# A change to a kernel

A Trainium2 kernel in Tile for eight cores. Each change is traced through the code before it is run; then its result is given, and at the end why.

## The inputs

From the reference program:

~~~python
D_MODEL = 1024
BATCH = 1
SEQ = 2048
DEPTH = 1
GLA_HEADS = 4
GLA_VAL_WIDTH = D_MODEL // 2
GLA_DV = GLA_VAL_WIDTH // GLA_HEADS
GLA_DK = GLA_DV // 2
GLA_KEY_WIDTH = GLA_HEADS * GLA_DK
GLA_GATE_RANK = 16
GLA_TAU = 16.0
GLA_CHUNK = 64
ATT_WIDTH = D_MODEL - GLA_VAL_WIDTH
ATT_HEAD_DIM = 64
ATT_HEADS = ATT_WIDTH // ATT_HEAD_DIM
ROT_DIM = ATT_HEAD_DIM // 4
ROPE_THETA = 500000.0
DILATED_PATTERNS = ((128, 1), (512, 4), (2048, 16))
MIX_WIDTH = GLA_VAL_WIDTH + ATT_WIDTH
IN_WIDTH = 2 * GLA_KEY_WIDTH + 2 * GLA_VAL_WIDTH + 2 * GLA_GATE_RANK + 3 * ATT_WIDTH
MOE_GROUPS = 4
MOE_EXPERTS_PER_GROUP = 8
MOE_N_EXPERTS = MOE_GROUPS * MOE_EXPERTS_PER_GROUP
MOE_TOP_K = 2
MOE_D_FF = D_MODEL // 2
MOE_BLOCK = 128
EPS = 1e-6
NEG_INF = -1e30
kernel_name = 'hybrid_gla_dilated_attn_hier_moe'
_drawn_inputs = setup_float32
def setup_float32(seed: int = 0) -> dict:
    key = jax.random.key(0)
    ks = jax.random.split(key, 18)
    def nrm(k, shape, scale):
        return jax.random.normal(k, shape, jnp.float32) * scale
    return {
        'x': nrm(ks[0], (BATCH, SEQ, D_MODEL), 1.0),
        'norm1_w': 1.0 + nrm(ks[1], (DEPTH, D_MODEL), 0.02),
        'w_in': nrm(ks[2], (DEPTH, D_MODEL, IN_WIDTH), D_MODEL ** -0.5),
        'gla_fwd_gate_w': nrm(ks[3], (DEPTH, GLA_GATE_RANK, GLA_KEY_WIDTH), GLA_GATE_RANK ** -0.5),
        'gla_fwd_gate_b': nrm(ks[4], (DEPTH, GLA_KEY_WIDTH), 0.1),
        'gla_bwd_gate_w': nrm(ks[5], (DEPTH, GLA_GATE_RANK, GLA_KEY_WIDTH), GLA_GATE_RANK ** -0.5),
        'gla_bwd_gate_b': nrm(ks[6], (DEPTH, GLA_KEY_WIDTH), 0.1),
        'gla_norm_w': 1.0 + nrm(ks[7], (DEPTH, GLA_DV), 0.02),
        'w_out': nrm(ks[8], (DEPTH, MIX_WIDTH, D_MODEL), MIX_WIDTH ** -0.5),
        'norm2_w': 1.0 + nrm(ks[9], (DEPTH, D_MODEL), 0.02),
        'router_group_w': nrm(ks[10], (DEPTH, D_MODEL, MOE_GROUPS), D_MODEL ** -0.5),
        'router_group_b': nrm(ks[11], (DEPTH, MOE_GROUPS), 0.01),
        'router_expert_w': nrm(ks[12], (DEPTH, MOE_GROUPS, D_MODEL, MOE_EXPERTS_PER_GROUP), D_MODEL ** -0.5),
        'router_expert_b': nrm(ks[13], (DEPTH, MOE_GROUPS, MOE_EXPERTS_PER_GROUP), 0.01),
        'expert_w_gate': nrm(ks[14], (DEPTH, MOE_N_EXPERTS, D_MODEL, MOE_D_FF), D_MODEL ** -0.5),
        'expert_w_up': nrm(ks[15], (DEPTH, MOE_N_EXPERTS, D_MODEL, MOE_D_FF), D_MODEL ** -0.5),
        'expert_w_down': nrm(ks[16], (DEPTH, MOE_N_EXPERTS, MOE_D_FF, D_MODEL), MOE_D_FF ** -0.5),
        'final_norm_w': 1.0 + nrm(ks[17], (D_MODEL,), 0.02),
    }
def setup_float32(seed=0):
    import zlib
    import numpy as np
    out = dict(_drawn_inputs(seed))
    spreads = {}
    factors = {'router_group_b': 4.781, 'router_expert_b': 3.526, 'final_norm_w': 2.877}
    for name, (base, spread) in spreads.items():
        noise = np.random.default_rng([zlib.crc32(name.encode()), seed]).standard_normal(out[name].shape)
        drawn = base * np.exp(spread * noise) if base else spread * noise
        out[name] = __import__('jax').numpy.asarray(drawn.astype(out[name].dtype))
    for name, factor in factors.items():
        out[name] = (out[name] * factor).astype(out[name].dtype)
    return out
def setup_inputs():
    return {k: jnp.asarray(v).astype(jnp.bfloat16) for k, v in setup_float32(0).items()}
~~~

## The kernel

This version passes the check below.

~~~python
from contextlib import ExitStack
import numpy as np
import concourse.bass as bass
from concourse import mybir
from concourse.libnrt import PhysicalAddress, get_dma_mask_from_physical, logical_to_physical_core_id
G = [list(range(8))]
AF = mybir.ActivationFunctionType
OP = mybir.AluOpType
AX = mybir.AxisListType
BF = mybir.dt.bfloat16
F32 = mybir.dt.float32
U32 = mybir.dt.uint32
I32 = mybir.dt.int32
SYNC = mybir.DependencyClass.Sync
DATA = mybir.DependencyReason.DATA
CAP = 100
CELL = 64
def input_shard_spec():
    ax = ("core_a", "core_b", "hbm")
    s = (None, ax, None, None)
    return {"x": (None, ax, None), "expert_w_gate": s, "expert_w_up": s, "expert_w_down": s}
def _bf16_consts():
    p = np.arange(128)[:, None]
    q = np.arange(128)[None, :]
    c = {}
    c["trif"] = (p <= q).astype(np.float32) - (p <= 63)
    c["trib"] = (p >= q).astype(np.float32) - (p >= 64)
    ex = np.zeros((128, 4))
    ex[:, 0] = (np.arange(128) <= 63)
    ex[:, 1] = (np.arange(128) > 63)
    ex[:, 2] = (np.arange(128) >= 64)
    ex[:, 3] = (np.arange(128) < 64)
    c["ex"] = ex
    c["maskf"] = (p <= q)
    c["maskb"] = (p >= q)
    w = np.arange(256)[None, :]
    c["band"] = ((w - p) >= 0) & ((w - p) <= 128)
    c["ustrict"] = (p < q)
    c["ones"] = np.ones((128, 128))
    c["iota"] = np.broadcast_to(np.arange(CAP)[None, :], (128, CAP))
    v = np.zeros((128, 8, 4, 4))
    v[:, :, :, 0] = np.arange(8)[None, :, None]
    v[:, :, :, 1] = np.arange(128)[:, None, None]
    v[:, :, :, 3] = 1.0
    c["vals0"] = v.reshape(128, -1)
    c["vals1"] = v.reshape(128, -1)
    return c
def _f32_consts():
    c = {}
    half = 8
    inv = 500000.0 ** (-(np.arange(0, 16, 2, dtype=np.float32) / 16.0))
    t = np.arange(16)[None, :, None] * 128 + np.arange(128)[:, None, None]
    ang = t.astype(np.float32) * inv[None, None, :].astype(np.float32)
    c["cos"] = np.cos(ang).reshape(128, -1)
    c["sin"] = np.sin(ang).reshape(128, -1)
    r = np.ones((128, 4, 8))
    r[:, :, 0] = 0
    c["reset"] = r.reshape(128, -1)
    c["eps"] = np.full((128, 1), 1e-6)
    c["iota8"] = np.broadcast_to(np.arange(8)[None, :], (128, 8))
    c["mhalf"] = np.full((128, 2), -0.5)
    c["mln8"] = np.full((128, 1), -np.log(8.0))
    return c
def _blob(nc, pool, consts, dt, name, eng, npdt):
    n = sum(v.shape[1] for v in consts.values())
    arr = np.concatenate([np.asarray(v, dtype=np.float32) for v in consts.values()], axis=1)
    dram = nc.inline_tensor(np.ascontiguousarray(arr.astype(npdt)), name=name + "_tab")
    t = pool.tile([128, n], dt, name=name)
    eng.dma_start(out=t[:], in_=dram[:, :])
    out, o = {}, 0
    for k, v in consts.items():
        out[k] = t[:, o:o + v.shape[1]]
        o += v.shape[1]
    return out
def kernel(tc, ins, outs):
    import ml_dtypes
    nc = tc.nc
    V, S, P, T, SP = nc.vector, nc.scalar, nc.gpsimd, nc.tensor, nc.sync
    st = ExitStack()
    per = st.enter_context(tc.sbuf_pool(name="per", bufs=1))
    dp = st.enter_context(tc.tile_pool(name="dram", bufs=1, space=bass.MemoryType.DRAM))
    pid = SP.partition_id()
    x = ins["x"][0]
    idt = nc.inline_tensor(np.eye(128).astype(ml_dtypes.bfloat16), name="ident_tab")
    ident = per.tile([128, 128], BF, name="ident")
    mh = per.tile([128, 8], F32, name="mh")
    P.memset(mh[:], -0.5)
    zr = per.tile([128, 512], BF, name="zr")
    V.memset(zr[:], 0.0)
    h_ = per.tile([128, 2, 1024], F32, name="h")
    MRa = per.tile([64, 8, 256], BF, name="MRa")
    wo = per.tile([128, 4, 1024], BF, name="wo")
    qs = ExitStack()
    Q = qs.enter_context(tc.sbuf_pool(name="q", bufs=1))
    MX = Q.tile([128, 2048], BF, name="MX")
    MRg_ = Q.tile([64, 8, 256], BF, name="MRg")
    MRg = MRg_[:]
    MG = Q.tile([128, 4, 256], BF, name="MG")
    wog = Q.tile([128, 4, 1024], BF, name="wog")
    gs = ExitStack()
    GP = gs.enter_context(tc.sbuf_pool(name="g", bufs=1))
    us = ExitStack()
    U = us.enter_context(tc.sbuf_pool(name="u", bufs=1))
    ps_stack = ExitStack()
    ps = ps_stack.enter_context(tc.psum_pool(name="ps", bufs=2))
    psx_ = ExitStack()
    psx = psx_.enter_context(tc.psum_pool(name="psx", bufs=3))
    def nosync(a, b):
        tc.add_manual_dep(a.ins, b.ins.name, mybir.DependencyInfo(mybir.DependencyClass.NoSync, DATA), reason="order")
    xo = Q.tile([128, 2, 1024], BF, name="xo")
    SP.dma_start(out=xo[:], in_=x.rearrange("(t p) d -> p t d", p=128))
    SP.dma_start(out=ident[:], in_=idt[:, :])
    n1 = per.tile([128, 8], BF, name="n1")
    SP.dma_start(out=n1[:], in_=ins["norm1_w"][0].rearrange("(p k) -> p k", k=8))
    for i in range(8):
        wu = ps.tile([128, 512], F32, name="wu", tag="mm")
        T.matmul(wu[:], lhsT=zr[:, 0:128], rhs=zr[:], start=True, stop=True)
    n1f = per.tile([128, 8], F32, name="n1f")
    V.tensor_copy(n1f[:], n1[:])
    ss = per.tile([128, 2], F32, name="ss")
    msg = U.tile([128, 2, 1026], BF, name="msg")
    uall = []
    for t in range(2):
        jk = U.tile([128, 1024], BF, name="junk")
        S.activation(jk[:], xo[:, t], AF.Square, accum_out=ss[:, t:t + 1])
        V.tensor_copy(msg[:, t, 1024:1025], ss[:, t:t + 1])
        V.tensor_tensor(msg[:, t, 1025:1026], ss[:, t:t + 1], msg[:, t, 1024:1025], op=OP.subtract)
        pt = psx.tile([128, 8, 128], BF, name="pt", tag="mx")
        xk = xo[:, t].rearrange("p (d k) -> p k d", k=8)
        for k in range(8):
            T.transpose(pt[:, k, :], xk[:, k, :], ident[:])
        V.tensor_tensor(msg[:, t, 0:1024].rearrange("p (k f) -> p k f", k=8), pt[:],
                        n1f[:].unsqueeze(2).to_broadcast([128, 8, 128]), op=OP.mult)
        ua = U.tile([128, 8, 1026], BF, name=f"uall{t}")
        uall.append(ua)
        with tc.collective(replica_groups=G, shared_outs=[ua[:]], sems=1) as cc:
            (rs,) = cc.sems
            inc = cc.remote_dma_broadcast_einops(ua[:], msg[:, t], remote_sem=rs, repeat="R p f -> S p R f")
            cc.wait_inc(rs, inc, acquire=[ua[:]])
    for i in range(24):
        wu = ps.tile([128, 512], F32, name="wu", tag="mm")
        T.matmul(wu[:], lhsT=zr[:, 0:128], rhs=zr[:], start=True, stop=True)
    rstd = per.tile([128, 2], F32, name="rstd")
    win = U.tile([128, 8, 416], BF, name="win")
    wv = ins["w_in"][0].rearrange("(p k) c -> p k c", k=8)
    hh = (pid // 2) * 64
    for dst, src, n in ((0, pid * 64 + 1568, 64), (64, pid * 64 + 2080, 64), (128, pid * 64 + 2592, 64),
                        (192, 1536, 32), (288, hh, 64), (352, hh + 256, 64), (224, pid * 64 + 512, 64)):
        sl = slice(src, src + n) if isinstance(src, int) else bass.ds(src, n)
        SP.dma_start(out=win[:, :, dst:dst + n], in_=wv[:, :, sl])
    cf = _blob(nc, per, _f32_consts(), F32, "cf", SP, np.float32)
    GW = per.tile([128, 128], BF, name="GW")
    P.memset(GW[:], 0.0)
    SP.dma_start(out=GW[64:80, 0:64], in_=ins["gla_fwd_gate_w"][0][:, bass.ds(hh, 64)])
    SP.dma_start(out=GW[80:96, 64:128], in_=ins["gla_bwd_gate_w"][0][:, bass.ds(hh, 64)])
    SP.dma_start(out=GW[96:97, 0:64], in_=ins["gla_fwd_gate_b"][:, bass.ds(hh, 64)])
    SP.dma_start(out=GW[96:97, 64:128], in_=ins["gla_bwd_gate_b"][:, bass.ds(hh, 64)])
    cb = _blob(nc, per, _bf16_consts(), BF, "cb", SP, ml_dtypes.bfloat16)
    cb["ident"] = ident[:]
    wg = U.tile([128, 8, 512], BF, name="wgate")
    SP.dma_start(out=wg[:], in_=wv[:, :, 1024:1536])
    gnw = per.tile([128, 1], BF, name="gnw")
    SP.dma_start(out=gnw[:], in_=ins["gla_norm_w"][0].rearrange("(p o) -> p o", o=1))
    ebt = nc.inline_tensor(np.arange(32, dtype=np.float32).reshape(8, 4), name="ebase_tab")
    ebase = per.tile([128, 4], F32, name="ebase")
    SP.dma_start(out=ebase[:], in_=ebt[bass.ds(pid, 1), :].to_broadcast([128, 4]))
    rw = per.tile([128, 8, 36], BF, name="rw")
    rwe = per.tile([128, 4, 8, 8], BF, name="rwe")
    rwg = per.tile([128, 8, 4], BF, name="rwg")
    SP.dma_start(out=rwe[:], in_=ins["router_expert_w"][0].rearrange("g (p k) e -> p g k e", k=8))
    SP.dma_start(out=rwg[:], in_=ins["router_group_w"][0].rearrange("(p k) g -> p k g", k=8))
    rb = per.tile([128, 36], BF, name="rb")
    SP.dma_start(out=rb[:, 0:4], in_=ins["router_group_b"][:, :].to_broadcast([128, 4]))
    SP.dma_start(out=rb[:, 4:36], in_=ins["router_expert_b"][:, :, :].rearrange("a g e -> a (g e)").to_broadcast([128, 32]))
    n2 = per.tile([128, 1024], BF, name="n2")
    SP.dma_start(out=n2[:], in_=ins["norm2_w"][:, :].to_broadcast([128, 1024]))
    fw = per.tile([128, 1024], BF, name="fw")
    SP.dma_start(out=fw[:], in_=ins["final_norm_w"][:].unsqueeze(0).to_broadcast([128, 1024]))
    RSv = per.tile([128, 2, 8], F32, name="RSv")
    stg = [dp.tile([8 * CELL, 1024], BF, name=f"stg{t}") for t in range(2)]
    dv = dp.tile([2048, 64], BF, name="dv")
    N = Q.tile([128, 16, 416], BF, name="N")
    QA = Q.tile([64, 2, 2048], BF, name="QA")
    QV = Q.tile([128, 2048], BF, name="QV")
    QG = Q.tile([128, 2, 2048], BF, name="QG")
    P.memset(QV[96:128, :], 0.0)
    P.memset(QV[96:97, :], 1.0)
    zt = U.tile([128, 1024], BF, name="zt")
    P.memset(zt[:], 0.0)
    VP = [GP.tile([128, 16, 128], BF, name=f"VP{i}") for i in range(3)]
    for i in range(3):
        P.memset(VP[i][:, :, 0:64], 1.0)
    cosv = cf["cos"].rearrange("p (t f) -> p t f", f=8)
    sinv = cf["sin"].rearrange("p (t f) -> p t f", f=8)
    eb = GP.tile([128, 2048], BF, name="eb")
    ei = GP.tile([128, 2048], BF, name="ei")
    AF_ = [GP.tile([128, 16, 128], BF, name=f"a{d}") for d in range(2)]
    em = GP.tile([128, 16, 2], F32, name="em")
    KV = GP.tile([128, 64, 16], F32, name="KV")
    sgw = Q.tile([64, 8, 256], BF, name="sgw")
    def tiles(g):
        n0 = 8 * (g % 2) + g // 2
        return slice(n0, n0 + 7, 2)
    def rtiles(g):
        n0 = 9 - 8 * (g % 2) - g // 2
        return slice(n0, n0 + 7, 2)
    def stage_a(g):
        t, r0 = g // 2, 4 * (g % 2)
        if r0 == 0:
            V.tensor_tensor(RSv[:, t], uall[t][:, :, 1024], uall[t][:, :, 1025], op=OP.add)
            V.tensor_scalar(RSv[:, t], RSv[:, t], 1.0 / 1024, 1e-6, op0=OP.mult, op1=OP.add)
            P.tensor_tensor(out=RSv[:, t], in0=RSv[:, t], in1=mh[:], op=OP.pow)
        for r in range(r0, r0 + 4):
            tt = 2 * r + t
            pn = psx.tile([128, 416], F32, name="pn", tag="mx")
            for k in range(8):
                T.matmul(pn[:], lhsT=uall[t][:, r, 128 * k:128 * k + 128], rhs=win[:, k, :], start=(k == 0), stop=(k == 7))
            if r % 2:
                S.activation(N[:, tt, :], pn[:], AF.Copy, scale=RSv[:, t, r:r + 1])
            else:
                V.tensor_scalar_mul(N[:, tt, :], pn[:], RSv[:, t, r:r + 1])
    def stage_b(g):
        tl = tiles(g)
        tn = list(range(16))[tl]
        qv = QV[:].rearrange("p (t f) -> p t f", t=16)
        qg = QG[:].rearrange("p i (t f) -> p i t f", t=16)
        qa = QA[:].rearrange("p i (t f) -> p i t f", t=16)
        SP.dma_start(out=dv[:].rearrange("(t p) d -> p t d", p=128)[:, tl], in_=N[:, tl, 128:192])
        qk = N[:, tl, 0:128].rearrange("p t (b c) -> p t b c", b=2)
        a1, a2 = qk[:, :, :, 0:8], qk[:, :, :, 8:16]
        cs = cosv[:, tl].unsqueeze(2).to_broadcast([128, 4, 2, 8])
        sn = sinv[:, tl].unsqueeze(2).to_broadcast([128, 4, 2, 8])
        rr = [Q.tile([128, 4, 2, 8], F32, name=f"r{i}") for i in range(4)]
        V.tensor_tensor(rr[0][:], a1, cs, op=OP.mult)
        V.tensor_tensor(rr[1][:], a2, sn, op=OP.mult)
        V.tensor_tensor(rr[2][:], a2, cs, op=OP.mult)
        V.tensor_tensor(rr[3][:], a1, sn, op=OP.mult)
        V.tensor_tensor(a1, rr[0][:], rr[1][:], op=OP.subtract)
        V.tensor_tensor(a2, rr[2][:], rr[3][:], op=OP.add)
        nd = Q.tile([128, 4, 2, 2, 64], BF, name="nd")
        for i in range(2):
            P.tensor_copy(out=nd[:, :, i], in_=N[:, tl, 288 + 64 * i:352 + 64 * i].unsqueeze(2).to_broadcast([128, 4, 2, 64]))
        pv = ps.tile([128, 4, 128], BF, name="pv", tag="at")
        for j in range(4):
            T.transpose(pv[:, j, :], N[:, tn[j], 128:256], ident[:])
        S.copy(qv[0:96, tl], pv[0:96])
        pg = ps.tile([128, 2, 4, 128], BF, name="pg2", tag="at")
        for i in range(2):
            for j in range(4):
                T.transpose(pg[:, i, j, :], nd[:, j, i].rearrange("p a b -> p (a b)"), ident[:])
        S.copy(qg[:, :, tl], pg[:])
        pa = ps.tile([64, 2, 4, 128], BF, name="pa2", tag="at")
        for i in range(2):
            for j in range(4):
                T.transpose(pa[:, i, j, :], N[:, tn[j], 64 * i:64 * i + 64], ident[:])
        V.tensor_copy(qa[:, :, tl], pa[:])
    def gates():
        V.tensor_scalar(ss[:], ss[:], 1.0 / 1024, 1e-6, op0=OP.mult, op1=OP.add)
        P.tensor_tensor(out=rstd[:], in0=ss[:], in1=mh[:, 0:2], op=OP.pow)
        gn = U.tile([128, 2, 512], BF, name="gn")
        for t in range(2):
            pg = psx.tile([128, 512], F32, name="pg", tag="mx")
            for k in range(8):
                T.matmul(pg[:], lhsT=msg[:, t, 128 * k:128 * k + 128], rhs=wg[:, k, :], start=(k == 0), stop=(k == 7))
            a = S.activation(gn[:, t], pg[:], AF.Silu, scale=rstd[:, t:t + 1])
        pre = S.preload_act_table_set("natural_log_exp_and_others")
        nosync(pre, a)
        gnf = per.tile([128, 1], F32, name="gnf")
        V.tensor_copy(gnf[:], gnw[:])
        pt = psx.tile([128, 4, 2, 128], BF, name="pt", tag="mx")
        for t in range(2):
            for h in range(4):
                T.transpose(pt[:, h, t, :], gn[:, t, 128 * h:128 * h + 128], ident[:])
        sgv = sgw[:].rearrange("p (h i) f -> p h i f", i=2)
        for i in range(2):
            hs = slice(64 * i, 64 * i + 64)
            V.tensor_scalar_mul(sgv[:, :, i, :], pt[hs].rearrange("p h t f -> p h (t f)"), gnf[hs])
        return pre
    def act(*a, **k):
        nosync(S.activation(*a, **k), pre)
    def stage_c(g):
        tl, rv = tiles(g), rtiles(g)
        tn = list(range(16))[tl]
        ebv, eiv = (a[:].rearrange("p (t f) -> p t f", t=16)[:, tl] for a in (eb, ei))
        qg = QG[:].rearrange("p i (t f) -> p i t f", t=16)
        pz = ps.tile([128, 4, 128], F32, name="pz", tag="mm")
        for j in range(4):
            n = tn[j]
            T.matmul(pz[:, j, :], lhsT=QV[64:128, 128 * n:128 * n + 128], rhs=GW[64:128, :], start=True, stop=True)
        az = U.tile([128, 4, 128], F32, name="az", bufs=2)
        la = U.tile([128, 4, 128], BF, name="la", bufs=2)
        act(az[:], pz[:], AF.Abs)
        act(az[:], az[:], AF.Exp, scale=-1.0)
        act(az[:], az[:], AF.Ln, bias=1.0)
        V.scalar_tensor_tensor(la[:], pz[:], 0.0, az[:], op0=OP.min, op1=OP.subtract)
        pe = ps.tile([128, 4, 2], F32, name="pe", tag="mm")
        pb = ps.tile([128, 4, 128], F32, name="pb", tag="mm")
        for j in range(4):
            T.matmul(pe[0:64, j, :], lhsT=la[:, j, 0:64], rhs=cb["ex"][:, 0:2], start=True, stop=True)
            T.matmul(pe[64:128, 3 - j, :], lhsT=la[:, j, 64:128], rhs=cb["ex"][:, 2:4], start=True, stop=True)
        for j in range(4):
            T.matmul(pb[0:64, j, :], lhsT=la[:, j, 0:64], rhs=cb["trif"], start=True, stop=True)
            T.matmul(pb[64:128, j, :], lhsT=la[:, j, 64:128], rhs=cb["trib"], start=True, stop=True)
        act(eiv, pb[:], AF.Exp, scale=-1.0 / 16)
        V.tensor_tensor(eiv, eiv, qg[:, 1, tl], op=OP.mult)
        act(em[0:64, tl, :], pe[0:64], AF.Exp, scale=1.0 / 16)
        act(em[64:128, rv, :], pe[64:128], AF.Exp, scale=1.0 / 16)
        act(ebv, pb[:], AF.Exp, scale=1.0 / 16, bias=cf["mln8"])
        V.tensor_tensor(ebv, ebv, qg[:, 0, tl], op=OP.mult)
        for d, mk in ((0, "maskf"), (1, "maskb")):
            pa = psx.tile([128, 4, 128], F32, name="pa", bufs=1)
            for j in range(4):
                nl = slice(128 * tn[j], 128 * tn[j] + 128)
                T.matmul(pa[:, j, :], lhsT=ei[64 * d:64 * d + 64, nl], rhs=eb[64 * d:64 * d + 64, nl],
                         start=True, stop=True)
            V.tensor_tensor(AF_[d][:, tl], pa[:], cb[mk].unsqueeze(1).to_broadcast([128, 4, 128]), op=OP.mult)
        kiT = U.tile([128, 4, 128], BF, name="kiT", bufs=2)
        pk = ps.tile([128, 4, 128], BF, name="pk", tag="mm")
        for j in range(4):
            n = tn[j]
            T.transpose(pk[:, j, :], ei[:, 128 * n:128 * n + 128], ident[:])
        S.copy(kiT[:], pk[:])
        pkv = ps.tile([128, 4, 64], F32, name="pkv", tag="mm")
        for j in range(4):
            n = tn[j]
            T.matmul(pkv[0:64, j, :], lhsT=kiT[:, j, 0:64], rhs=N[:, n, 224:288], start=True, stop=True)
            T.matmul(pkv[64:128, 3 - j, :], lhsT=kiT[:, j, 64:128], rhs=N[:, n, 224:288], start=True, stop=True)
        for h0, s_ in ((0, tl), (64, rv)):
            hs = slice(h0, h0 + 64)
            V.tensor_tensor(KV[hs, :, s_], pkv[hs].rearrange("p j v -> p v j"),
                            em[hs, s_, 1].unsqueeze(1).to_broadcast([64, 64, 4]), op=OP.mult)
    def vclass():
        SP.dma_start(out=VP[2][:, :, 64:128], in_=dv[:].rearrange("(p c) d -> p c d", c=16))
        for c in range(4):
            d = SP.dma_start(out=VP[1][:, 4 * c:4 * c + 4, 64:128],
                             in_=dv[:].rearrange("(b p c) d -> c p b d", b=4, c=4)[c])
        return d
    stage_a(0)
    pre = gates()
    stage_a(1)
    stage_b(0)
    stage_c(0)
    stage_a(2)
    stage_b(1)
    stage_c(1)
    stage_a(3)
    stage_b(2)
    stage_c(2)
    stage_b(3)
    vlast = vclass()
    P.tensor_copy(out=VP[0][:, :, 64:128], in_=N[:, :, 128:192])
    stage_c(3)
    chunks = [vlast, vlast]
    def held(out, in_):
        d = SP.dma_start(out=out, in_=in_)
        tc.add_manual_dep(d.ins, chunks[-2].ins.name, mybir.DependencyInfo(SYNC, DATA), reason="throttle")
        chunks.append(d)
    for t in range(2):
        for i in range(4):
            held(stg[t][128 * i:128 * i + 128, :], zt[:])
    held(wog[:], ins["w_out"][0, 0:512].rearrange("(c p) d -> p c d", p=128))
    held(wo[:], ins["w_out"][0, 512:1024].rearrange("(c p) d -> p c d", p=128))
    P.tensor_copy(out=rw[:, :, 0:4], in_=rwg[:])
    for g in range(4):
        P.tensor_copy(out=rw[:, :, 4 + 8 * g:12 + 8 * g], in_=rwe[:, g])
    us.close()
    psx_.close()
    ws_ = ExitStack()
    WP = ws_.enter_context(tc.sbuf_pool(name="w", bufs=1, side="right", reuse_waits="tile"))
    eg = WP.tile([128, 4, 8, 512], BF, name="eg")
    eu = WP.tile([128, 4, 8, 512], BF, name="eu")
    for e in range(4):
        held(eg[:, e], ins["expert_w_gate"][0, e].rearrange("(p k) f -> p k f", k=8))
        held(eu[:, e], ins["expert_w_up"][0, e].rearrange("(p k) f -> p k f", k=8))
    el = GP.tile([128, 16], F32, name="el")
    V.tensor_tensor(el[:], em[:, :, 0], em[:, :, 1], op=OP.mult)
    V.memset(el[:, 0:1], 0.0)
    SC = KV
    ELB = GP.tile([128, 64, 16], F32, name="ELB", tag="t4")
    S.copy(ELB[:], el[:].unsqueeze(1).to_broadcast([128, 64, 16]))
    V.tensor_tensor_scan(SC[:].rearrange("p a b -> p (a b)"), ELB[:].rearrange("p a b -> p (a b)"),
                         KV[:].rearrange("p a b -> p (a b)"), 0.0, op0=OP.mult, op1=OP.add)
    SM = GP.tile([128, 16, 64], BF, name="SM")
    P.memset(SM[0:64, 0, :], 0.0)
    P.memset(SM[64:128, 15, :], 0.0)
    V.tensor_tensor(SM[0:64, 1:16, :], SC[0:64, :, 0:15].rearrange("p v n -> p n v"),
                    em[0:64, 1:16, 0:1].to_broadcast([64, 15, 64]), op=OP.mult)
    V.tensor_tensor(SM[64:128, 14::-1, :], SC[64:128, :, 0:15].rearrange("p v n -> p n v"),
                    em[64:128, 1:16, 0:1].to_broadcast([64, 15, 64]), op=OP.mult)
    for b in range(4):
        po = ps.tile([64, 4, 128], F32, name="po", tag="mm")
        for j in range(4):
            n = 4 * b + j
            nl = slice(128 * n, 128 * n + 128)
            T.matmul(po[:, j, :], lhsT=N[:, n, 224:288], rhs=AF_[0][:, n, :], start=True, stop=False)
            T.matmul(po[:, j, :], lhsT=N[:, n, 224:288], rhs=AF_[1][:, n, :], start=False, stop=False)
            T.matmul(po[:, j, :], lhsT=SM[:, n, :], rhs=eb[:, nl], start=False, stop=True)
        S.copy(MX[0:64, 512 * b:512 * b + 512], po[:].rearrange("p j f -> p (j f)"))
    with tc.collective(replica_groups=G, shared_outs=[MRg], sems=1) as cc:
        (rs,) = cc.sems
        inc = cc.remote_dma_broadcast_einops(MRg, MX[0:64], remote_sem=rs, rearrange="R p (S f) -> S p R f")
        cc.wait_inc(rs, inc, acquire=[MRg])
    os_ = ExitStack()
    pso = os_.enter_context(tc.psum_pool(name="pso", bufs=1))
    OT = [pso.tile([128, 512], F32, name=f"OT{b}") for b in range(4)]
    for b in range(4):
        T.matmul(OT[b][:], lhsT=zr[:, 0:128], rhs=zr[:], start=True, stop=False, skip_group_check=True)
    KT, QT = QA[:, 1, :], QA[:, 0, :]
    near, mid, far = [], [], []
    for j in range(16):
        lo, hi = max(0, 128 * j - 64), min(2048, 128 * j + 192)
        segs, s = [], lo
        while s < hi:
            e_ = min(hi, (s // 512 + 1) * 512)
            segs.append((s - lo, e_ - s, s // 512, s % 512, 1))
            s = e_
        near.append((KT[:, 128 * j:128 * j + 128], QT[:, lo:hi], hi - lo, lo - (128 * j - 64), VP[0][:, j, :], segs))
    for c in range(4):
        for b in range(4):
            lo, hi = max(0, 128 * b - 64), min(512, 128 * b + 192)
            segs, s = [], lo
            while s < hi:
                e_ = min(hi, (s // 128 + 1) * 128)
                segs.append((s - lo, e_ - s, s // 128, 4 * (s % 128) + c, 4))
                s = e_
            k0 = 512 * b + c
            mid.append((KT[:, k0:k0 + 509:4], QT[:, 4 * lo + c:4 * (hi - 1) + c + 1:4], hi - lo,
                        lo - (128 * b - 64), VP[1][:, 4 * c + b, :], segs))
    for c in range(16):
        segs = [(32 * b, 32, b, c, 16) for b in range(4)]
        far.append((KT[:, c:c + 2033:16], QT[:, c:c + 2033:16], 128, 64, VP[2][:, c, :], segs))
    groups = ([far[i:i + 4] for i in range(0, 16, 4)] + [mid[i:i + 2] for i in range(0, 16, 2)]
              + [near[i:i + 2] for i in range(0, 16, 2)])
    left = [sum(1 for grp in groups for b_ in grp for s in b_[5] if s[2] == b) for b in range(4)]
    for gi, grp in enumerate(groups):
        tot = sum(b_[2] for b_ in grp)
        pS = ps.tile([128, 512], F32, name="pS", tag="at")
        o = 0
        for (k_, q_, n_, m_, v_, segs) in grp:
            T.matmul(pS[:, o:o + n_], lhsT=k_, rhs=q_, start=True, stop=True)
            o += n_
        pt = GP.tile([128, 512], BF, name="pP", bufs=3)
        act(pt[:, 0:tot], pS[:, 0:tot], AF.Exp, scale=0.125)
        if all(b_[2] == 256 for b_ in grp):
            V.tensor_tensor(pt[:].rearrange("p (a f) -> p a f", a=2), pt[:].rearrange("p (a f) -> p a f", a=2),
                            cb["band"].unsqueeze(1).to_broadcast([128, 2, 256]), op=OP.mult)
        elif len(grp) == 4:
            V.tensor_tensor(pt[:].rearrange("p (a f) -> p a f", a=4), pt[:].rearrange("p (a f) -> p a f", a=4),
                            cb["band"][:, 64:192].unsqueeze(1).to_broadcast([128, 4, 128]), op=OP.mult)
        else:
            o = 0
            for (k_, q_, n_, m_, v_, segs) in grp:
                V.tensor_tensor(pt[:, o:o + n_], pt[:, o:o + n_], cb["band"][:, m_:m_ + n_], op=OP.mult)
                o += n_
        o = 0
        for (k_, q_, n_, m_, v_, segs) in grp:
            for (s0, sn_, bk, c0, stp) in segs:
                left[bk] -= 1
                T.matmul(OT[bk][:, c0:c0 + stp * (sn_ - 1) + 1:stp], lhsT=v_, rhs=pt[:, o + s0:o + s0 + sn_],
                         start=False, stop=(left[bk] == 0), skip_group_check=True)
            o += n_
    for b in range(4):
        rc = GP.tile([128, 512], F32, name="rc", bufs=2)
        act(rc[64:128], OT[b][0:64, :], AF.Ln)
        act(rc[64:128], rc[64:128], AF.Exp, scale=-1.0)
        V.tensor_tensor(MX[64:128, 512 * b:512 * b + 512], OT[b][64:128, :], rc[64:128], op=OP.mult)
    sq = GP.tile([64, 8, 256], BF, name="sq", tag="t4")
    V.tensor_tensor(sq[:], MRg, MRg, op=OP.mult)
    V.tensor_tensor(MRg, MRg, sgw[:], op=OP.mult)
    mrv = MRg.rearrange("p (h i) f -> p h i f", i=2)
    for hp in range(2):
        hs = slice(2 * hp, 2 * hp + 2)
        pq = ps.tile([64, 2, 256], F32, name="pq", tag="mm")
        for i in range(2):
            h = 2 * hp + i
            T.matmul(pq[:, i, :], lhsT=cb["ones"][0:64, 0:64], rhs=sq[:, 2 * h, :], start=True, stop=False)
            T.matmul(pq[:, i, :], lhsT=cb["ones"][0:64, 0:64], rhs=sq[:, 2 * h + 1, :], start=False, stop=True)
        gr = GP.tile([64, 2, 256], F32, name="gr")
        V.tensor_scalar(gr[:], pq[:], 1.0 / 128, 1e-6, op0=OP.mult, op1=OP.add)
        act(gr[:], gr[:], AF.Ln)
        grb = GP.tile([64, 2, 256], BF, name="grb")
        act(grb[:], gr[:], AF.Exp, scale=-0.5)
        for i in range(2):
            V.tensor_tensor(MG[64 * i:64 * i + 64, hs], mrv[:, hs, i, :], grb[:], op=OP.mult)
    for t in range(2):
        for c in range(2):
            py = ps.tile([128, 512], F32, name="py", tag="mm")
            for k in range(4):
                T.matmul(py[:], lhsT=MG[:, k, 128 * t:128 * t + 128], rhs=wog[:, k, 512 * c:512 * c + 512],
                         start=(k == 0), stop=(k == 3))
            V.tensor_tensor(h_[:, t, 512 * c:512 * c + 512], py[:], xo[:, t, 512 * c:512 * c + 512], op=OP.add)
    os_.close()
    ps_stack.close()
    with tc.collective(replica_groups=G, shared_outs=[MRa[:]], sems=1) as cc:
        (rs,) = cc.sems
        inc = cc.remote_dma_broadcast_einops(MRa[:], MX[64:128], remote_sem=rs, rearrange="R p (S f) -> S p R f")
        cc.wait_inc(rs, inc, acquire=[MRa[:]])
    gs.close()
    qs.close()
    ps_stack = ExitStack()
    ps = ps_stack.enter_context(tc.psum_pool(name="psn", bufs=4))
    ms_ = ExitStack()
    M = ms_.enter_context(tc.sbuf_pool(name="m", bufs=1, reuse_waits="tile"))
    ps2_ = ms_.enter_context(tc.psum_pool(name="ps2", bufs=2))
    MA = M.tile([128, 4, 256], BF, name="MA")
    u2 = M.tile([128, 2, 1024], BF, name="u2")
    junk = M.tile([128, 1024], BF, name="junk2")
    ed = M.tile([128, 4, 4, 1024], BF, name="ed")
    lg = M.tile([128, 2, 36], F32, name="lg")
    wt = M.tile([128, 2, 2], F32, name="wt")
    ro = M.tile([128, 2, 2], U32, name="ro")
    eid = M.tile([128, 2, 2], F32, name="eid")
    gix = M.tile([128, 2, 4], U32, name="gix")
    six = M.tile([128, 2, 4], U32, name="six")
    RT = [M.tile([128, 8, 2], BF, name=f"RT{t}") for t in range(2)]
    z2 = M.tile([128, 128], BF, name="z2")
    V.memset(z2[:], 0.0)
    u2d = dp.tile([2048, 1024], BF, name="u2d")
    u2v = u2d[:].rearrange("(t r p) d -> t p r d", r=8, t=2)
    rcv = [dp.tile([8 * CELL, 1024], BF, name=f"rcv{t}") for t in range(2)]
    fin0 = dp.tile([8, 128, 1024], BF, name="fin0")
    fin1 = [dp.tile([8, 128, 512], BF, name=f"fin1{c}") for c in range(2)]
    mrv = MRa[:].rearrange("p (h i) f -> p h i f", i=2)
    V.tensor_copy(MA[0:64], mrv[:, :, 0, :])
    V.tensor_copy(MA[64:128], mrv[:, :, 1, :])
    def rnorm(t):
        S.activation(junk[:], h_[:, t], AF.Square, accum_out=ss[:, t:t + 1])
        S.activation(ss[:, t:t + 1], ss[:, t:t + 1], AF.Ln, scale=1.0 / 1024, bias=cf["eps"])
        S.activation(rstd[:, t:t + 1], ss[:, t:t + 1], AF.Exp, scale=-0.5)
    def project(t):
        for c in range(2):
            cl = slice(512 * c, 512 * c + 512)
            py = ps.tile([128, 512], F32, name="py", tag="mm")
            for k in range(4):
                T.matmul(py[:], lhsT=MA[:, k, 128 * t:128 * t + 128], rhs=wo[:, k, cl], start=(k == 0), stop=(k == 3))
            V.tensor_tensor(h_[:, t, cl], py[:], h_[:, t, cl], op=OP.add)
        rnorm(t)
        V.scalar_tensor_tensor(u2[:, t], h_[:, t], rstd[:, t:t + 1], n2[:], op0=OP.mult, op1=OP.mult)
    def share(t):
        with tc.collective(replica_groups=G, shared_outs=[u2v[t]], sems=1) as cc:
            (rs,) = cc.sems
            inc = cc.remote_dma_broadcast_einops(u2v[t], u2[:, t], remote_sem=rs, repeat="R p d -> S p R d")
            cc.wait_inc(rs, inc, acquire=[u2v[t]])
    def route(t, R):
        pt = ps.tile([128, 8, 128], BF, name="pt", tag="mm")
        uk = u2[:, t].rearrange("p (d k) -> p k d", k=8)
        for k in range(8):
            T.transpose(pt[:, k, :], uk[:, k, :], cb["ident"])
        u2T = R.tile([128, 8, 128], BF, name="u2T")
        V.tensor_copy(u2T[:], pt[:])
        pl = ps.tile([128, 36], F32, name="pl", tag="mm")
        for k in range(8):
            T.matmul(pl[:], lhsT=u2T[:, k, :], rhs=rw[:, k, :], start=(k == 0), stop=(k == 7))
        V.tensor_tensor(lg[:, t, :], pl[:], rb[:], op=OP.add)
        glp = R.tile([128, 8], F32, name="glp")
        V.memset(glp[:], -1e30)
        V.tensor_copy(glp[:, 0:4], lg[:, t, 0:4])
        gm = R.tile([128, 8], F32, name="gm")
        gi = R.tile([128, 8], U32, name="gi")
        V.max(out=gm[:], in_=glp[:])
        V.max_index(out=gi[:], in_max=gm[:], in_values=glp[:])
        gf = R.tile([128, 1], F32, name="gf")
        V.tensor_copy(gf[:], gi[:, 0:1])
        ohg = R.tile([128, 4], F32, name="ohg")
        V.tensor_scalar(ohg[:], cf["iota8"][:, 0:4], gf[:], None, op0=OP.is_equal)
        tm = R.tile([128, 4, 8], F32, name="tm")
        V.tensor_tensor(tm[:], lg[:, t, 4:36].rearrange("p (g e) -> p g e", g=4),
                        ohg[:].unsqueeze(2).to_broadcast([128, 4, 8]), op=OP.mult)
        es = R.tile([128, 8], F32, name="es")
        V.tensor_reduce(es[:], tm[:].rearrange("p g e -> p e g"), axis=AX.X, op=OP.add)
        emx = R.tile([128, 8], F32, name="emx")
        eix = R.tile([128, 8], U32, name="eix")
        V.max(out=emx[:], in_=es[:])
        V.max_index(out=eix[:], in_max=emx[:], in_values=es[:])
        e2 = R.tile([128, 2], F32, name="e2")
        V.tensor_copy(e2[:], eix[:, 0:2])
        V.scalar_tensor_tensor(eid[:, t], gf[:].to_broadcast([128, 2]), 8.0, e2[:], op0=OP.mult, op1=OP.add)
        rp = R.tile([128, 2], BF, name="rp")
        V.tensor_copy(rp[:], eid[:, t])
        with tc.collective(replica_groups=G, shared_outs=[RT[t][:]], sems=1) as cc:
            (rs,) = cc.sems
            inc = cc.remote_dma_broadcast_einops(RT[t][:], rp[:], remote_sem=rs, repeat="R p f -> S p R f")
            cc.wait_inc(rs, inc, acquire=[RT[t][:]])
        return gm, emx
    def lists(t, R):
        m2 = R.tile([128, 4, 8, 2], BF, name="m2")
        for e in range(4):
            V.tensor_scalar(m2[:, e], RT[t][:], ebase[:, e:e + 1], None, op0=OP.is_equal)
        mm = R.tile([128, 4, 8], BF, name="mm_")
        V.tensor_tensor(mm[:], m2[:, :, :, 0], m2[:, :, :, 1], op=OP.add)
        mf = mm[:].rearrange("p e r -> p (e r)")
        inc_ = R.tile([128, 32], F32, name="inc_")
        V.tensor_tensor_scan(inc_[:], cf["reset"], mf, 0.0, op0=OP.mult, op1=OP.add)
        exc = R.tile([128, 32], BF, name="exc")
        V.tensor_tensor(exc[:], inc_[:], mf, op=OP.subtract)
        pp = ps.tile([128, 32], F32, name="pp", tag="mm")
        T.matmul(pp[:], lhsT=cb["ustrict"], rhs=mf, start=True, stop=False)
        T.matmul(pp[:], lhsT=cb["ones"], rhs=exc[:], start=False, stop=True)
        posm = R.tile([128, 4, 8], F32, name="posm")
        V.scalar_tensor_tensor(posm[:].rearrange("p e r -> p (e r)"), pp[:], 1.0, mf, op0=OP.add, op1=OP.mult)
        V.tensor_scalar(posm[:], posm[:], -1.0, None, op0=OP.add)
        mt = R.tile([128, 8], BF, name="mt")
        pex = R.tile([128, 4, 8], F32, name="pex")
        V.memset(pex[:, 0], 0.0)
        V.tensor_copy(pex[:, 1], mm[:, 0])
        V.tensor_tensor(pex[:, 2], pex[:, 1], mm[:, 1], op=OP.add)
        V.tensor_tensor(pex[:, 3], pex[:, 2], mm[:, 2], op=OP.add)
        V.tensor_tensor(mt[:], pex[:, 3], mm[:, 3], op=OP.add)
        pj = ps.tile([128, 8], F32, name="pj", tag="mm")
        T.matmul(pj[:], lhsT=cb["ustrict"], rhs=mt[:], start=True, stop=True)
        V.tensor_tensor(pex[:], pex[:], pj[:].unsqueeze(1).to_broadcast([128, 4, 8]), op=OP.add)
        big = R.tile([128, 4, 8], F32, name="big")
        V.tensor_scalar(big[:], pex[:], float(CELL), 4096.0, op0=OP.is_ge, op1=OP.mult)
        vals = cb[f"vals{t}"].rearrange("p (r e v) -> p r e v", e=4, v=4)
        V.tensor_tensor(vals[:, :, :, 2].rearrange("p r e -> p e r"), pex[:], big[:], op=OP.add)
        OH = R.tile([128, 8, 4, CAP], BF, name="OH")
        for r in range(8):
            for e in range(4):
                V.tensor_scalar(OH[:, r, e], cb["iota"], posm[:, e, r:r + 1], None, op0=OP.is_equal)
        pi_ = ps.tile([128, 4, 4], F32, name="pi", tag="mm")
        T.matmul(pi_[:].rearrange("p a b -> p (a b)"), lhsT=z2[:], rhs=z2[:, 0:16], start=True, stop=False,
                 skip_group_check=True)
        for r in range(8):
            for e in range(4):
                T.matmul(pi_[0:CAP, e, :], lhsT=OH[:, r, e, :], rhs=vals[:, r, e, :],
                         start=False, stop=(r == 7), skip_group_check=True)
        xv = R.tile([128, 4, 4], F32, name="xv")
        t1 = R.tile([128, 4], F32, name="t1")
        V.tensor_copy(xv[:], pi_[:])
        V.scalar_tensor_tensor(t1[:], xv[:, :, 0], 128.0, xv[:, :, 1], op0=OP.mult, op1=OP.add)
        V.tensor_scalar(gix[:, t], t1[:], 1024.0 * t, None, op0=OP.add)
        t3 = R.tile([128, 4], F32, name="t3")
        V.scalar_tensor_tensor(t3[:], xv[:, :, 0], float(CELL), xv[:, :, 2], op0=OP.mult, op1=OP.add)
        t2 = R.tile([128, 4], F32, name="t2")
        V.tensor_scalar(t2[:], xv[:, :, 3], -4096.0, 4096.0, op0=OP.mult, op1=OP.add)
        V.tensor_tensor(t3[:], t3[:], t2[:], op=OP.add)
        V.tensor_copy(six[:, t], t3[:])
    def weights(t, R, gm, emx):
        ge = R.tile([128, 4], F32, name="ge")
        V.tensor_scalar(ge[:], lg[:, t, 0:4], gm[:, 0:1], None, op0=OP.subtract)
        Z = R.tile([128, 1], F32, name="Z")
        S.activation(ge[:], ge[:], AF.Exp, accum_out=Z[:])
        ex = R.tile([128, 1], F32, name="ex")
        V.tensor_tensor(ex[:], emx[:, 1:2], emx[:, 0:1], op=OP.subtract)
        xe = S.activation(ex[:], ex[:], AF.Exp)
        V.scalar_tensor_tensor(Z[:], ex[:], 1.0, Z[:], op0=OP.add, op1=OP.mult)
        V.reciprocal(wt[:, t, 0:1], Z[:])
        V.tensor_tensor(wt[:, t, 1:2], wt[:, t, 0:1], ex[:], op=OP.mult)
        ci = R.tile([128, 2], I32, name="ci")
        V.tensor_copy(ci[:], eid[:, t])
        V.tensor_single_scalar(ci[:], ci[:], 2, op=OP.arith_shift_right)
        cr = R.tile([128, 2], F32, name="cr")
        V.tensor_copy(cr[:], ci[:])
        coh = R.tile([128, 2, 8], F32, name="coh")
        V.tensor_tensor(coh[:], cf["iota8"].unsqueeze(1).to_broadcast([128, 2, 8]),
                        cr[:].unsqueeze(2).to_broadcast([128, 2, 8]), op=OP.is_equal)
        cnt = R.tile([128, 8], BF, name="cnt")
        V.tensor_tensor(cnt[:], coh[:, 0], coh[:, 1], op=OP.add)
        pc = ps.tile([128, 8], F32, name="pc", tag="mm")
        T.matmul(pc[:], lhsT=cb["ustrict"], rhs=cnt[:], start=True, stop=True)
        V.tensor_tensor(coh[:], coh[:], pc[:].unsqueeze(1).to_broadcast([128, 2, 8]), op=OP.mult)
        jo = R.tile([128, 2], F32, name="jo")
        V.tensor_reduce(jo[:], coh[:], axis=AX.X, op=OP.add)
        sm_ = R.tile([128, 1], F32, name="sm")
        V.tensor_tensor(sm_[:], cr[:, 0:1], cr[:, 1:2], op=OP.is_equal)
        lt = R.tile([128, 2], F32, name="lt")
        V.tensor_tensor(lt[:, 0:1], eid[:, t, 1:2], eid[:, t, 0:1], op=OP.is_lt)
        V.tensor_tensor(lt[:, 1:2], eid[:, t, 0:1], eid[:, t, 1:2], op=OP.is_lt)
        V.scalar_tensor_tensor(jo[:], lt[:], sm_[:], jo[:], op0=OP.mult, op1=OP.add)
        V.scalar_tensor_tensor(jo[:], cr[:], float(CELL), jo[:], op0=OP.mult, op1=OP.add)
        V.tensor_scalar_min(jo[:], jo[:], float(8 * CELL - 1))
        V.tensor_copy(ro[:, t], jo[:])
        return xe
    rs_ = ExitStack()
    R = rs_.enter_context(tc.sbuf_pool(name="r", bufs=2, reuse_waits="tile"))
    E = rs_.enter_context(tc.sbuf_pool(name="e", bufs=1, reuse_waits="tile"))
    xg = {}
    def fetch(t, e):
        xg[t, e] = E.tile([128, 1024], BF, name="xg", bufs=6)
        P.indirect_dma_start(out=xg[t, e][0:CAP, :], out_offset=None, in_=u2d[:],
                             in_offset=bass.IndirectOffsetOnAxis(ap=gix[0:CAP, t, e:e + 1], axis=0))
    def ffn(t, e):
        xk = xg[t, e][0:CAP].rearrange("p (d k) -> p k d", k=8)
        pt = ps.tile([128, 8, 128], BF, name="pt", tag="mm")
        for k in range(8):
            T.transpose(pt[:, k, 0:CAP], xk[:, k, :], cb["ident"][0:CAP, 0:CAP])
        xT = E.tile([128, 8, CAP], BF, name="xT", bufs=2)
        V.tensor_copy(xT[:], pt[:, :, 0:CAP])
        hT = E.tile([128, 4, CAP], BF, name="hT", bufs=2)
        pgt = ps2_.tile([128, 4, CAP], F32, name="pgt")
        put = ps2_.tile([128, 4, CAP], F32, name="put")
        for W_, pd in ((eg, pgt), (eu, put)):
            for f in range(4):
                for k in range(8):
                    T.matmul(pd[:, f, :], lhsT=W_[:, e, k, 128 * f:128 * f + 128], rhs=xT[:, k, :],
                             start=(k == 0), stop=(k == 7))
        sl_ = E.tile([128, 4, CAP], F32, name="sl", bufs=2)
        nosync(S.activation(sl_[:], pgt[:], AF.Silu), xe)
        V.tensor_tensor(hT[:], put[:], sl_[:], op=OP.mult)
        yb = E.tile([128, 1024], BF, name="yb", bufs=3)
        for c in range(2):
            pd = ps.tile([128, 512], F32, name="pd", tag="mm")
            for f in range(4):
                T.matmul(pd[0:CAP, :], lhsT=hT[:, f, :], rhs=ed[:, e, f, 512 * c:512 * c + 512],
                         start=(f == 0), stop=(f == 3))
            S.copy(yb[0:CAP, 512 * c:512 * c + 512], pd[0:CAP, :])
        P.indirect_dma_start(out=stg[t][:], out_offset=bass.IndirectOffsetOnAxis(ap=six[0:CAP, t, e:e + 1], axis=0),
                             in_=yb[0:CAP, :], in_offset=None, bounds_check=8 * CELL - 1, oob_is_err=False)
    yg = E.tile([128, 2, 2, 1024], BF, name="yg")
    fo = E.tile([128, 2, 1024], BF, name="fo")
    def back(t):
        with tc.collective(replica_groups=G, shared_outs=[rcv[t][:]], sems=1) as cc:
            (rs,) = cc.sems
            inc = cc.remote_dma_broadcast_einops(rcv[t][:].flatten(), stg[t][:].flatten(), remote_sem=rs,
                                                 rearrange="R (S c) -> S (R c)")
            cc.wait_inc(rs, inc, acquire=[rcv[t][:]])
        for a in range(2):
            P.indirect_dma_start(out=yg[:, t, a, :], out_offset=None, in_=rcv[t][:],
                                 in_offset=bass.IndirectOffsetOnAxis(ap=ro[:, t, a:a + 1], axis=0))
    def combine(t):
        for a in range(2):
            V.scalar_tensor_tensor(h_[:, t], yg[:, t, a, :], wt[:, t, a:a + 1], h_[:, t], op0=OP.mult, op1=OP.add)
        S.activation(junk[:], h_[:, t], AF.Square, accum_out=ss[:, t:t + 1])
        V.tensor_scalar(ss[:, t:t + 1], ss[:, t:t + 1], 1.0 / 1024, 1e-6, op0=OP.mult, op1=OP.add)
        P.tensor_tensor(out=rstd[:, t:t + 1], in0=ss[:, t:t + 1], in1=mh[:, 0:1], op=OP.pow)
        for c in range(2):
            cl = slice(512 * c, 512 * c + 512)
            V.scalar_tensor_tensor(fo[:, t, cl], h_[:, t, cl], rstd[:, t:t + 1], fw[:, cl], op0=OP.mult, op1=OP.mult)
    dst = outs[0][0].rearrange("(r t p) d -> t r p d", r=8, t=2)
    for e in range(4):
        held(ed[:, e], ins["expert_w_down"][0, e].rearrange("(k p) d -> p k d", p=128))
    project(0)
    share(0)
    g0 = route(0, R)
    project(1)
    share(1)
    g1 = route(1, R)
    lists(0, R)
    for e in range(4):
        fetch(0, e)
    weights(0, R, *g0)
    xe = weights(1, R, *g1)
    lists(1, R)
    fetch(1, 0)
    for e in range(4):
        ffn(0, e)
        if e < 3:
            fetch(1, e + 1)
    back(0)
    ffn(1, 0)
    ffn(1, 1)
    combine(0)
    with tc.collective(replica_groups=G, shared_outs=[fin0[:]], sems=1) as cc:
        (rs,) = cc.sems
        inc = cc.remote_dma_broadcast_einops(fin0[:].rearrange("r p d -> p r d"), fo[:, 0], remote_sem=rs,
                                             repeat="R p d -> S p R d")
        cc.wait_inc(rs, inc, acquire=[fin0[:]])
    SP.dma_start(out=dst[0], in_=fin0[:])
    ffn(1, 2)
    ffn(1, 3)
    back(1)
    combine(1)
    with tc.collective(replica_groups=G, shared_outs=[fin1[0][:], fin1[1][:]], sems=2) as cc:
        for arm in tc.SwitchCoreId([mybir.EngineType.Pool, mybir.EngineType.SP], n=512):
            rank = arm.logical % 8
            first = arm.logical - rank
            phys = [logical_to_physical_core_id(first + r, arm.node_id_4, trn_type="TRN2") for r in range(8)]
            to = PhysicalAddress.from_phys(phys[0])
            for c in range(2):
                cc.remote_dma(fin1[c][rank], fo[:, 1, 512 * c:512 * c + 512], remote_sem=cc.sems[c], pid=to.pnc,
                              routing_id=arm.pa.rid,
                              dma_engine_mask=get_dma_mask_from_physical(phys[rank], phys[0]))
            if rank == 0:
                got = sum(bin(get_dma_mask_from_physical(p, phys[0])).count("1") for p in phys)
                for c in range(2):
                    cc.wait_inc(cc.sems[c], got, acquire=[fin1[c][:]])
                    SP.dma_start(out=dst[1][:, :, 512 * c:512 * c + 512], in_=fin1[c][:])
    rs_.close()
    ws_.close()
    ms_.close()
    ps_stack.close()
    st.close()
~~~

## The check

Each version is built for the chip and then run in the instruction-level simulator with its race detector on. The run must end, and the outputs must be finite and agree with the reference within bounds. A version can fail by a data race, a semaphore race, a deadlock, NaN or inf, wrong values, a read of memory that it has not written, or a refusal by the build. The simulator fills memory that was never written with NaN and refuses most reads of bytes that still belong to an earlier tile. Tile gives a tile its slot at its first write; tiles of one tag take their slots in the order in which the code first writes them, while other ready work may be reordered; a deadlock over slots is found when the kernel is built.

## Change 1, to the kernel above

~~~diff
--- before.py
+++ after.py
@@ -431,8 +431,36 @@
         far.append((KT[:, c:c + 2033:16], QT[:, c:c + 2033:16], 128, 64, VP[2][:, c, :], segs))
     groups = ([far[i:i + 4] for i in range(0, 16, 4)] + [mid[i:i + 2] for i in range(0, 16, 2)]
               + [near[i:i + 2] for i in range(0, 16, 2)])
+    def gate():
+        sq = GP.tile([64, 8, 256], BF, name="sq", tag="t4")
+        V.tensor_tensor(sq[:], MRg, MRg, op=OP.mult)
+        V.tensor_tensor(MRg, MRg, sgw[:], op=OP.mult)
+        mrv = MRg.rearrange("p (h i) f -> p h i f", i=2)
+        for hp in range(2):
+            hs = slice(2 * hp, 2 * hp + 2)
+            pq = ps.tile([64, 2, 256], F32, name="pq", tag="mm")
+            for i in range(2):
+                h = 2 * hp + i
+                T.matmul(pq[:, i, :], lhsT=cb["ones"][0:64, 0:64], rhs=sq[:, 2 * h, :], start=True, stop=False)
+                T.matmul(pq[:, i, :], lhsT=cb["ones"][0:64, 0:64], rhs=sq[:, 2 * h + 1, :], start=False, stop=True)
+            gr = GP.tile([64, 2, 256], F32, name="gr")
+            V.tensor_scalar(gr[:], pq[:], 1.0 / 128, 1e-6, op0=OP.mult, op1=OP.add)
+            act(gr[:], gr[:], AF.Ln)
+            grb = GP.tile([64, 2, 256], BF, name="grb")
+            act(grb[:], gr[:], AF.Exp, scale=-0.5)
+            for i in range(2):
+                V.tensor_tensor(MG[64 * i:64 * i + 64, hs], mrv[:, hs, i, :], grb[:], op=OP.mult)
+        for t in range(2):
+            for c in range(2):
+                py = ps.tile([128, 512], F32, name="py", tag="mm")
+                for k in range(4):
+                    T.matmul(py[:], lhsT=MG[:, k, 128 * t:128 * t + 128], rhs=wog[:, k, 512 * c:512 * c + 512],
+                             start=(k == 0), stop=(k == 3))
+                V.tensor_tensor(h_[:, t, 512 * c:512 * c + 512], py[:], xo[:, t, 512 * c:512 * c + 512], op=OP.add)
     left = [sum(1 for grp in groups for b_ in grp for s in b_[5] if s[2] == b) for b in range(4)]
     for gi, grp in enumerate(groups):
+        if gi == 12:
+            gate()
         tot = sum(b_[2] for b_ in grp)
         pS = ps.tile([128, 512], F32, name="pS", tag="at")
         o = 0
@@ -464,31 +492,6 @@
         act(rc[64:128], OT[b][0:64, :], AF.Ln)
         act(rc[64:128], rc[64:128], AF.Exp, scale=-1.0)
         V.tensor_tensor(MX[64:128, 512 * b:512 * b + 512], OT[b][64:128, :], rc[64:128], op=OP.mult)
-    sq = GP.tile([64, 8, 256], BF, name="sq", tag="t4")
-    V.tensor_tensor(sq[:], MRg, MRg, op=OP.mult)
-    V.tensor_tensor(MRg, MRg, sgw[:], op=OP.mult)
-    mrv = MRg.rearrange("p (h i) f -> p h i f", i=2)
-    for hp in range(2):
-        hs = slice(2 * hp, 2 * hp + 2)
-        pq = ps.tile([64, 2, 256], F32, name="pq", tag="mm")
-        for i in range(2):
-            h = 2 * hp + i
-            T.matmul(pq[:, i, :], lhsT=cb["ones"][0:64, 0:64], rhs=sq[:, 2 * h, :], start=True, stop=False)
-            T.matmul(pq[:, i, :], lhsT=cb["ones"][0:64, 0:64], rhs=sq[:, 2 * h + 1, :], start=False, stop=True)
-        gr = GP.tile([64, 2, 256], F32, name="gr")
-        V.tensor_scalar(gr[:], pq[:], 1.0 / 128, 1e-6, op0=OP.mult, op1=OP.add)
-        act(gr[:], gr[:], AF.Ln)
-        grb = GP.tile([64, 2, 256], BF, name="grb")
-        act(grb[:], gr[:], AF.Exp, scale=-0.5)
-        for i in range(2):
-            V.tensor_tensor(MG[64 * i:64 * i + 64, hs], mrv[:, hs, i, :], grb[:], op=OP.mult)
-    for t in range(2):
-        for c in range(2):
-            py = ps.tile([128, 512], F32, name="py", tag="mm")
-            for k in range(4):
-                T.matmul(py[:], lhsT=MG[:, k, 128 * t:128 * t + 128], rhs=wog[:, k, 512 * c:512 * c + 512],
-                         start=(k == 0), stop=(k == 3))
-            V.tensor_tensor(h_[:, t, 512 * c:512 * c + 512], py[:], xo[:, t, 512 * c:512 * c + 512], op=OP.add)
     os_.close()
     ps_stack.close()
     with tc.collective(replica_groups=G, shared_outs=[MRa[:]], sems=1) as cc:
@@ -520,6 +523,9 @@
     rcv = [dp.tile([8 * CELL, 1024], BF, name=f"rcv{t}") for t in range(2)]
     fin0 = dp.tile([8, 128, 1024], BF, name="fin0")
     fin1 = [dp.tile([8, 128, 512], BF, name=f"fin1{c}") for c in range(2)]
+    for i in range(8):
+        wu = ps2_.tile([128, 4, CAP], F32, name="pgt")
+        T.matmul(wu[:].rearrange("p a b -> p (a b)"), lhsT=z2[:], rhs=zr[:, 0:4 * CAP], start=True, stop=True)
     mrv = MRa[:].rearrange("p (h i) f -> p h i f", i=2)
     V.tensor_copy(MA[0:64], mrv[:, :, 0, :])
     V.tensor_copy(MA[64:128], mrv[:, :, 1, :])
@@ -540,7 +546,7 @@
         with tc.collective(replica_groups=G, shared_outs=[u2v[t]], sems=1) as cc:
             (rs,) = cc.sems
             inc = cc.remote_dma_broadcast_einops(u2v[t], u2[:, t], remote_sem=rs, repeat="R p d -> S p R d")
-            cc.wait_inc(rs, inc, acquire=[u2v[t]])
+            return cc.wait_inc(rs, inc, acquire=[u2v[t]])
     def route(t, R):
         pt = ps.tile([128, 8, 128], BF, name="pt", tag="mm")
         uk = u2[:, t].rearrange("p (d k) -> p k d", k=8)
@@ -614,9 +620,10 @@
         vals = cb[f"vals{t}"].rearrange("p (r e v) -> p r e v", e=4, v=4)
         V.tensor_tensor(vals[:, :, :, 2].rearrange("p r e -> p e r"), pex[:], big[:], op=OP.add)
         OH = R.tile([128, 8, 4, CAP], BF, name="OH")
-        for r in range(8):
-            for e in range(4):
-                V.tensor_scalar(OH[:, r, e], cb["iota"], posm[:, e, r:r + 1], None, op0=OP.is_equal)
+        for r in range(0, 8, 2):
+            V.tensor_tensor(OH[:, r:r + 2], cb["iota"].unsqueeze(1).unsqueeze(1).to_broadcast([128, 2, 4, CAP]),
+                            posm[:, :, r:r + 2].rearrange("p e r -> p r e").unsqueeze(3).to_broadcast([128, 2, 4, CAP]),
+                            op=OP.is_equal)
         pi_ = ps.tile([128, 4, 4], F32, name="pi", tag="mm")
         T.matmul(pi_[:].rearrange("p a b -> p (a b)"), lhsT=z2[:], rhs=z2[:, 0:16], start=True, stop=False,
                  skip_group_check=True)
@@ -727,14 +734,20 @@
             cl = slice(512 * c, 512 * c + 512)
             V.scalar_tensor_tensor(fo[:, t, cl], h_[:, t, cl], rstd[:, t:t + 1], fw[:, cl], op0=OP.mult, op1=OP.mult)
     dst = outs[0][0].rearrange("(r t p) d -> t r p d", r=8, t=2)
-    for e in range(4):
-        held(ed[:, e], ins["expert_w_down"][0, e].rearrange("(k p) d -> p k d", p=128))
     project(0)
-    share(0)
+    w0 = share(0)
     g0 = route(0, R)
     project(1)
-    share(1)
+    w1 = share(1)
     g1 = route(1, R)
+    for i in range(20):
+        wu = ps2_.tile([128, 4, CAP], F32, name="pgt")
+        T.matmul(wu[:].rearrange("p a b -> p (a b)"), lhsT=z2[:], rhs=zr[:, 0:4 * CAP], start=True, stop=True)
+    chunks += [w0, w0]
+    for e in range(4):
+        if e == 2:
+            chunks += [w1, w1]
+        held(ed[:, e], ins["expert_w_down"][0, e].rearrange("(k p) d -> p k d", p=128))
     lists(0, R)
     for e in range(4):
         fetch(0, e)
~~~

### Trace

1. The diff, hunk by hunk.
 - The gating and projection block (`sq`, `pq`, `gr`, `grb`, `MG`, `py`, `h_`) becomes `gate()`, called at `gi == 12`. It touches tags "t4" and "mm", `MRg`, `MG` and `h_`.
 - The old copy after the `rc` loop goes.
 - Eight zero matmuls write `ps2_` tiles named "pgt".
 - `share` returns the result of `cc.wait_inc`.
 - `OH` is built by 4 `tensor_tensor` compares instead of 32 `tensor_scalar` ones.
 - The `ed` loads move after `route(1, R)` and hang on `w0`, `w1` through `chunks`. Twenty more filler matmuls precede them.

2. Names in `gate()`. It assigns only locals (`sq`, `mrv`, `hs`, `h`, `gr`, `grb`, `pq`, `py`) and calls `V.tensor_tensor(MRg, ...)` without rebinding `MRg`. `ps` is rebound later, at `ps_stack = ExitStack()`, but the call comes before that. The later `mrv = MRa[:]...` sits in the outer scope, so neither view shadows the other. `gates` is a different name.

3. Does anything `gate()` reads arrive later than the call? `MRg` is filled by the collective whose `cc.wait_inc(rs, inc, acquire=[MRg])` precedes the group loop. `wog` is loaded by `held` before `us.close()`. `sgw` comes from `gates()`, and `xo` is the first load. `h_` has its first write here and is next touched in `project`. Every producer is earlier in the code, so tracked dependencies cover all reads.

4. PSUM at `gi == 12`. `ps` holds "mm" and "at" with 2 bufs each, 4 banks; `OT0`..`OT3` take 4 more, total 8. `pq` is 64 x 2 x 256 fp32 = 2048 B, one bank; `py` is 512 fp32, one bank. Both use "mm", last used by `po`, whose reader `S.copy(MX[0:64, ...])` frees it. The open `OT` accumulations lie in other banks, so the `start=True` of `pq` and `py` clears no `OT` bits. The Trainium skill's PSUM page bounds that clear to the bank holding the output. Within `pq`, i=0 completes its two matmuls before i=1 starts, so the shared bank loses no partial sum.

5. Slots in SBUF. `sq` shares "t4" with `ELB` (64 x 16 fp32 = 4096 B; `sq` is 8 x 256 bf16 = 4096 B). `ELB` is last read by the scan, long before. `gr` and `grb` rotate through one slot, hp=0 then hp=1. At hp=1 `gr` waits for the Exp that wrote `grb`; `grb` waits for two `MG` multiplies. None of those waits on anything later. The tag set and sizes of `GP` are the same as before.

6. Could TensorE stall in a cycle at group 12? The `pq` matmul waits for `sq`, which waits for remote `MRg` data. That data is each core's `MX[0:64]`, complete from `po` before the loop. No sender needs attention groups 12 to 19, so no core waits on work queued behind the stalled matmul. The `left` counts are unaffected by the call: the last write of each bank still carries `stop=True`.

7. Removed block. Its position after `rc` supplied no unique wait: `MX[64:128]` is written from `OT` and `rc`, and `MRa` is sent later from those rows. `os_.close()` and `ps_stack.close()` still follow every user.

8. Fillers. Is "pgt" the tag, or the variable `wu`? A new tag would make `ps2` 3 x 2 = 6 banks plus 4 of `psn` = 10, over 8. Lists such as `VP = [GP.tile(... name=f"VP{i}") ...]`, three live tiles in a `bufs=1` pool, need the given name to be the tag. So "pgt" shares with `ffn`'s tiles: 2 + 2 + 4 = 8 banks. Tile size is 4 x 100 x 4 = 1600 B, within a bank. Operands are `z2[:]` (128 x 128) and `zr[:, 0:400]`, with output 128 x 400, both inputs set by `V.memset` earlier. `zr` is in `per`, which stays open.

9. Filler rotation: trip 1 slot 0, trip 2 slot 1, trip 3 slot 0 after trip 1's matmul. Nothing reads them; trip 8 and the later 20 rotate likewise, and `ffn(0, 0)` takes a slot with `start=(k == 0)`, which overwrites. Bank reuse from `OT` or the old `ps` waits on `rc` and `h_` readers, which do not depend on the fillers.

10. `OH`, r=0, 2, 4, 6. Output `OH[:, r:r + 2]` is [128, 2, 4, 100]. In0 is iota [128, 100], unsqueezed twice and broadcast to the same shape. In1 is `posm[:, :, r:r + 2]` as [128, 2, 4], steps 1 and 8, then a step of 0 over 100. Is three free dimensions too many? The rotary `a1`, [128, 4, 2, 8] with steps 416, 64, 1, already runs through `tensor_tensor` with three that cannot merge. The last trip covers r = 6, 7; all 32 cells are written.

11. Values. Iota 0..99 is exact in bf16, and `posm` is an fp32 integer or -1. Both become fp32, so equality gives the same 0/1. `OH[p, r, e, c]` compares with `posm[p, e, r]`, the index of the old loop, so no transposition error arises. Both inputs start at partition 0, so the different-quadrant hang has no instance.

12. `chunks`. After `chunks += [w0, w0]`, e=0 takes `[-2]` = w0, and e=1 sees [..., w0, d0], again w0. At e=2 two `w1` entries are added, so e=2 and e=3 both take w1. `held` reads `.ins.name`, so `wait_inc` must return an instruction handle; its definition is not among the printed lines, so this is not decided here. A `return` inside `with` still closes the collective.

13. Can the new wait cycle? `ed` waits for share(0) and share(1), which need `u2` from `project`; `project` needs `MA`, `wo`, `h_`, not `ed`. `ffn` reads `ed` after the load in code order. Any SP work after the loads (`fin0` store) needs `ffn` anyway. `route`'s collectives precede the loads. Losing the throttle on `eg`/`eu` removes no data dependency, since `ed` is a separate tile and `ffn` waits on each tile's own load.

14. Weighing. No step gives a race, a short bank count or a changed value. The riskiest new access is the `ed` load tied to `w0`/`w1`, closed against a cycle by `share` preceding it and `project` not reading `ed`; what remains is the unseen return type of `wait_inc`. The mid-loop `gate()` is closed by the separate "mm" banks. The forecast is a pass.

Verdict before the run: it passes the check (chance of passing: 84 in 100).

### Result

The version passed the check.

## Why change 1 passed

A near version deadlocked:

~~~text
concourse.bass_interp.DeadlockException: Deadlock detected!
Core 0, ins I-1381, BassTilePoolBoundary (release boundary of pool q) from kernel.py::502 deadlocked waiting for instruction I-1426, InstMatmult from kernel.py::528 to complete in instruction I-1381
Core 0, ins I-1381, BassTilePoolBoundary (release boundary of pool q) from kernel.py::502 deadlocked waiting for instruction I-1412, InstMatmult from kernel.py::528 to complete in instruction I-1381
Core 0, ins I-1381, BassTilePoolBoundary (release boundary of pool q) from concourse/kernel
~~~

From that version to this one (the hunks that bear on the fault; one other is left out):

~~~diff
--- before.py
+++ after.py
@@ -526,5 +526,5 @@
     for i in range(8):
         wu = ps2_.tile([128, 4, CAP], F32, name="pgt")
-        T.matmul(wu[:].rearrange("p a b -> p (a b)"), lhsT=z2[:], rhs=MX[:, 2048 - 4 * CAP:2048], start=True, stop=True)
+        T.matmul(wu[:].rearrange("p a b -> p (a b)"), lhsT=z2[:], rhs=zr[:, 0:4 * CAP], start=True, stop=True)
     mrv = MRa[:].rearrange("p (h i) f -> p h i f", i=2)
     V.tensor_copy(MA[0:64], mrv[:, :, 0, :])
~~~

The place that could most easily have broken is the first filler loop, which is written after `gs.close()` and `qs.close()`. `MX` comes from `Q`, so it belongs to pool q, while `zr` comes from `per`, which stays open until `st.close()`. The passing line reads `rhs=zr[:, 0:4 * CAP]`, so no filler touches a closed pool.

The near version reads `rhs=MX[:, 2048 - 4 * CAP:2048]` there. Its message names the release boundary of pool q, waiting for InstMatmults I-1426 and I-1412. The line position in the message fits this first filler loop. The release of q counts every accessor of its tiles, so it waits for those matmuls.

The message shows only the boundary's side. The other side is likely that the fillers come after the boundary in the code, and their `z2` and PSUM tiles are made from pools opened after the closes. The rule comes from the message and the code: no tile of a pool may be used after that pool's close by an instruction that also uses a tile of a pool opened later on its bytes.

The repair has one more hunk, which is not printed here. The printed part of the message does not name it, and no run of the printed edit alone is shown.

`gate()` is kept right by its "mm" banks, separate from `OT`, and by inputs all produced earlier.

On a chip. No chip run of this version is shown, and a pass in the simulator leaves that open.

The trace in hindsight. Step 8 decided it: "`zr` is in `per`, which stays open" is the line that separates this version from the deadlocked one.

Step 10 is false: it gives `a1` "steps 416, 64, 1". `tiles(g)` steps by 2, so the first step is 2 x 416 = 832; three unmergeable free dimensions remain.

Step 14 ranks the `ed` load tied to `w0`/`w1` riskiest, above the filler operand.

Step 12 left the return value of `wait_inc` open; the passing build settles that `.ins.name` works on it.

To carry over. When filler matmuls are added after pool closes, check that every operand tile comes from a pool still open at that point in the code; a tile of a closed pool ties its release boundary to the new instruction.
